# A change to a kernel

A Trainium2 kernel in raw Bass. Each change is traced through the code before it is run; then its result is given, and at the end why.

## The inputs

From the reference program:

~~~python
D_MODEL = 2048
BATCH = 1
SEQ = 512
DEPTH = 2
CHUNK = 64
Q_BLOCK = 128
PLE_DIM = 256
HEAD_DIM = 128
N_HEADS_FOX = D_MODEL // HEAD_DIM
EXPAND = 128
N_HEADS_HG = D_MODEL // EXPAND
HG_V_DIM = D_MODEL // N_HEADS_HG
EPS = 1e-6
NEG = -1e30
kernel_name = "fox_hgrn2_interleaved_sandwich_ple"
_drawn_inputs = setup_inputs
def setup_inputs(seed: int = 0) -> dict:
    key = jax.random.key(seed)
    ks = jax.random.split(key, 16)
    D, H = D_MODEL, N_HEADS_FOX
    n_fox = (DEPTH + 1) // 2
    n_hg = DEPTH // 2
    nrm = lambda k, shape, fan: jax.random.normal(k, shape, jnp.float32) * fan ** -0.5
    gain = lambda k, shape: 1.0 + 0.05 * jax.random.normal(k, shape, jnp.float32)
    return {
        "x": jax.random.normal(ks[0], (BATCH, SEQ, D), jnp.float32),
        "p": jax.random.normal(ks[1], (DEPTH, BATCH, SEQ, PLE_DIM), jnp.float32),
        "w_in_fox": nrm(ks[2], (n_fox, D, 4 * D + H), D),
        "b_f_fox": jax.random.uniform(ks[3], (n_fox, H), jnp.float32, 1.0, 4.0),
        "g_q_fox": gain(ks[4], (n_fox, HEAD_DIM)),
        "g_k_fox": gain(ks[5], (n_fox, HEAD_DIM)),
        "w_out_fox": nrm(ks[6], (n_fox, D, D), D),
        "w_in_hg": nrm(ks[7], (n_hg, D, 4 * D), D),
        "lb_logits": 0.1 * jax.random.normal(ks[8], (DEPTH, D), jnp.float32),
        "g_o_hg": gain(ks[9], (n_hg, HG_V_DIM)),
        "w_out_hg": nrm(ks[10], (n_hg, D, D), D),
        "pre_norm": gain(ks[11], (DEPTH, D)),
        "post_norm": gain(ks[12], (DEPTH, D)),
        "w_pe": nrm(ks[13], (DEPTH, PLE_DIM, D), PLE_DIM),
        "w_pg": nrm(ks[14], (DEPTH, D, D), D),
    }
def setup_inputs(seed=0):
    import zlib
    import numpy as np
    out = dict(_drawn_inputs(seed))
    spreads = {}
    factors = {'lb_logits': 8.0}
    for name, (base, spread) in spreads.items():
        noise = np.random.default_rng([zlib.crc32(name.encode()), seed]).standard_normal(out[name].shape)
        drawn = base * np.exp(spread * noise) if base else spread * noise
        out[name] = __import__('jax').numpy.asarray(drawn.astype(out[name].dtype))
    for name, factor in factors.items():
        out[name] = (out[name] * factor).astype(out[name].dtype)
    return out
~~~

## The kernel

This version passes the check below. Parts that the changes do not touch are left out, as marked.

~~~python
from contextlib import ExitStack
import concourse.bass as bass
from concourse import mybir
F32 = mybir.dt.float32
F32R = mybir.dt.float32r
U8 = mybir.dt.uint8
ALU = mybir.AluOpType
ACT = mybir.ActivationFunctionType
AX = mybir.AxisListType
P = 128
S = 512
D = 2048
KT = D // P
TB = S // P
H = D // P
PLE = 256
PK = PLE // P
EPS = 1e-6
NEG = -1e30
LEVELS = 7
UB = 8
UPT = KT // UB
PE_UNITS = PK * KT // UB
RAW, RING = 2, 4
NORM_LAG = 3
HI_AHEAD, LO_AHEAD = 3, 2
U_PE = 0
U_F = U_PE + 2 * PE_UNITS
U_FOX = U_F + UPT
U_OUT = [U_FOX + 4 * UPT * H, 0]
U_PG = [U_OUT[0] + UPT * KT, 0]
U_HG = U_PG[0] + UPT * KT
U_OUT[1] = U_HG + 4 * UPT * H
U_PG[1] = U_OUT[1] + UPT * KT
U_END = U_PG[1] + UPT * KT
T_PE = 0
T_F = T_PE + 2 * KT
T_FOX = T_F + 1
T_OUT = [T_FOX + 4 * H, 0]
T_PG = [T_OUT[0] + KT, 0]
T_HG = T_PG[0] + KT
T_OUT[1] = T_HG + 4 * H
T_PG[1] = T_OUT[1] + KT
N_HG = T_FOX + 4 * H
FOX_FILL = {0: [(0, 0, 8)], 1: [(1, 0, 4)], 3: [(1, 4, 8)], 4: [(2, 0, 7)], 5: [(3, 0, 2)], 6: [(3, 2, 5)],
            7: [(3, 5, 7)]}
HG_FILL = {0: [(0, 0, 3)], 1: [(0, 3, 6)], 2: [(0, 6, 8)], 3: [(1, 0, 3)], 4: [(1, 3, 6)], 5: [(1, 6, 8)],
           6: [(2, 0, 3)], 7: [(2, 3, 6)], 8: [(2, 6, 7), (3, 0, 1)], 9: [(3, 1, 4)], 10: [(3, 4, 6)], 12: [(3, 6, 7)]}
FOX_HI = {0: (0, 2, []), 1: (2, 8, [3]), 2: (8, 15, []), 3: (0, 0, [4]), 5: (0, 0, [5])}
FOX_LO = {0: (0, 2, []), 1: (2, 6, []), 2: (6, 9, []), 3: (9, 11, [2]), 4: (11, 15, [3]), 6: (0, 0, [4]),
          7: (0, 0, [5])}
HG_HI = {0: (0, 6, []), 1: (6, 10, [3]), 2: (10, 15, []), 3: (0, 0, [4]), 5: (0, 0, [5])}
HG_LO = {0: (0, 6, []), 1: (6, 8, [2]), 2: (8, 11, [3]), 3: (11, 15, []), 4: (0, 0, [4]), 5: (0, 0, [5])}
G_PRE, G_POST, G_LB, G_Q, G_K, G_O, G_ROWS = 0, 2 * KT, 4 * KT, 6 * KT, 6 * KT + 1, 6 * KT + 2, 6 * KT + 3
def trunk(nc, x, p, w_in_fox, b_f_fox, g_q_fox, g_k_fox, w_out_fox, w_in_hg, lb_logits, g_o_hg,
          w_out_hg, pre_norm, post_norm, w_pe, w_pg, c_ident, c_causal, c_levels, out):
    pe_scr = nc.dram_tensor("pe_scr", (2 * KT, P, S), F32, kind="Internal").ap()
    c_scr = nc.dram_tensor("c_scr", (H, S), F32, kind="Internal").ap()
    def rows_of(w):
        return w.rearrange("(k p) n -> p k n", p=P)
# ... lines 61 to 63 left out
    x_tok = x[0].rearrange("(t p) n -> p t n", p=P)
    out_tok = out[0].rearrange("(t p) n -> p t n", p=P)
    ctx = ExitStack()
    with ctx:
        def sb(name, shape, dt=F32):
            return ctx.enter_context(nc.sbuf_tensor(name, shape, dt))
        def sem(name):
            return ctx.enter_context(nc.semaphore(name))
        ctx.enter_context(nc.allow_non_contiguous_dma(reason="one column of forget biases"))
        hT = sb("hT", [P, KT, S])
        xhi = sb("xhi", [P, KT, S], F32R)
        xlo = sb("xlo", [P, KT, S], F32R)
        yT = sb("yT", [P, KT, S])
# ... lines 77 to 83 left out
        levels = sb("levels", [P, LEVELS, S // 2], U8)
        gcol = sb("gcol", [P, P])
# ... lines 86 to 88 left out
        eps_c, one_c, bf_c = small[:, 0:1], small[:, 1:2], small[:, 2:3]
        negm, rsum = small[:, 4:8], small[:, 8:12]
        work = sb("work", [P, 15 * S])
        def wk(i, n=1):
            return work[:, i * S:(i + n) * S]
        q_t, k_t, v_t, z_t, tz_t, vtok = wk(0), wk(1), wk(2), wk(3), wk(4), wk(14)
        sqq, sqk, ckb, ckm = wk(5), wk(6), wk(7), wk(8)
        prob, probT = work[:, 9 * S:9 * S + 1280], work[:, 9 * S + 1280:9 * S + 2560]
        prob_at = [0, 128, 384, 768]
        probT_at = [0, 512, 896, 1152]
        osq, f_t, tree, att, kst, st, o_t, tq_t = (wk(i) for i in range(5, 13))
        sq2, acc = [wk(5), wk(6)], wk(13)
        tg2, pe2, hout2, ostage2 = [wk(0), wk(1)], [wk(2), wk(3)], [wk(7), wk(8)], [wk(9), wk(10)]
        xstage = [wk(i) for i in range(4)]
        pstage = [wk(7, 2), wk(9, 2)]
        pe_tile = [wk(12), wk(4), wk(5), wk(6)]
        embed_banks = [0, 1, 4, 5]
        grow = wk(11)[:, 0:P]
        level_in = work[:, 11 * S + P:11 * S + P + LEVELS * P // 2]
        fl, fa, fc, fone = wk(7), wk(8), wk(9), wk(10)
        FR = slice(P - 32, P)
        bank = [ctx.enter_context(nc.psum_tensor(f"bank{i}", [P, S], F32)) for i in range(8)]
        w_loaded = [sem(f"w_loaded{i}") for i in range(RAW)]
        hi_done, lo_done, w_used = sem("hi_done"), sem("lo_done"), sem("w_used")
        embed_done, tile_out = sem("embed_done"), sem("tile_out")
        xhi_done, x_ready = sem("xhi_done"), sem("x_ready")
        acc_zero, sq_done, acc_step = sem("acc_zero"), sem("sq_done"), sem("acc_step")
        norm_done, norm_rms, norm_ready = sem("norm_done"), sem("norm_rms"), sem("norm_ready")
        y_ready, yo_ready, yn_ready, hn_ready = sem("y_ready"), sem("yo_ready"), sem("yn_ready"), sem("hn_ready")
        tg_ready, h_new = sem("tg_ready"), sem("h_new")
        gvec_in, const_in, const_set, bias_in = sem("gvec_in"), sem("const_in"), sem("const_set"), sem("bias_in")
        p_in = [sem("p_in0"), sem("p_in1")]
        pt_p, phi_done, p_ready = sem("p_turned"), sem("phi_done"), sem("p_ready")
        x_in = [sem(f"x_in{i}") for i in range(4)]
        x_turned, h_ready = sem("x_turned"), sem("h_ready")
        g_turned, g_ready = sem("g_turned"), sem("g_ready")
        lb_sem, lb_exp = sem("lb_step"), sem("lb_exp")
        pe_stored = [sem(f"pe_stored{i}") for i in range(4)]
# ... lines 127 to 143 left out
        v_step = sem("v_step")
        def wait(eng, s, value):
            if not (isinstance(value, int) and value <= 0):
                eng.wait_ge(s, value)
        def end_of(k):
            return 2 * UPT - 1 if isinstance(k, int) and k == 0 else UPT * k + UPT
        def loop(eng, first, last, body):
            with eng.Fori(first, last) as i:
                body(i)
        block = ctx.enter_context(nc.Block())
        @block.sync
        def _(sp):
            def load(u, i, per, src, k=UB):
                n = u + per * i
                if not isinstance(n, int) or n >= RAW:
                    sp.wait_ge(lo_done, n - RAW + 1)
                dst = raw[:, u % RAW, :].rearrange("p (k n) -> p k n", k=k)
                sp.dma_start(dst, src).then_inc(w_loaded[u % RAW], 16)
            def tile_units(u, i, per, w, col):
                for j in range(UPT):
                    load(u + j, i, per, w[:, UB * j:UB * (j + 1), bass.ds(col, P)])
# ... lines 165 to 176 left out
            def fox_head(n):
                for j in range(4):
                    tile_units(U_FOX + UPT * j, n - 1, 4 * UPT, wf, n * P + (j * D - P))
            def hg_head(n):
                for j, part in enumerate((2, 1, 0, 3)):
                    tile_units(U_HG + UPT * j, n - 1, 4 * UPT, wh, n * P + (part * D - P))
            def square(u, w):
                def pair(i):
                    for j in range(2):
                        tile_units(u + UPT * j, i, 2 * UPT, w, (2 * i + j) * P)
                for m in range(2 * UPT):
                    half, j = m // 2, m % 2
                    load(u + m, 0, 0, w[:, UB * half:UB * (half + 1), j * P:(j + 1) * P])
                loop(sp, 2, KT // 2 + 1, lambda i: pair(i - 1))
            loop(sp, 1, H + 1, fox_head)
            square(U_OUT[0], wo[0])
            square(U_PG[0], wg[0])
            loop(sp, 1, H + 1, hg_head)
            square(U_OUT[1], wo[1])
            square(U_PG[1], wg[1])
        @block.gpsimd
        def _(pool):
            for i in range(2):
                pool.dma_start(pstage[i].rearrange("p (t n) -> p t n", t=TB),
                               p[i, 0].rearrange("(t p) n -> p t n", p=P)).then_inc(p_in[i], 16)
            def load_x(i):
                for j in range(4):
                    if not isinstance(i, int):
                        pool.wait_ge(x_turned, 4 * i + j - 3)
                    pool.dma_start(xstage[j].rearrange("p (t n) -> p t n", t=TB),
                                   x_tok[:, :, bass.ds((4 * i + j) * P, P)]).then_inc(x_in[j], 16)
            load_x(0)
            for dst, src in ((causal[:, :], c_causal), (level_in, c_levels)):
                pool.dma_start(dst, src).then_inc(const_in, 16)
            pool.wait_ge(const_set, 1)
            pool.dma_start(bf_c[P - H:P, :], b_f_fox.rearrange("a h -> h a")).then_inc(bias_in, 16)
            loop(pool, 1, KT // 4, load_x)
            def store_pe(i):
                for j in range(4):
                    pool.wait_ge(tile_out, 4 * i + j + 1)
                    pool.dma_start(pe_scr[4 * i + j], pe_tile[j]).then_inc(pe_stored[j], 16)
            loop(pool, 0, KT // 2, store_pe)
            pool.wait_ge(f_cum, 1)
            pool.dma_start(c_scr, fc[P - H:P, :]).then_inc(c_stored, 16)
            pool.wait_ge(c_stored, 16)
            def decay_row(g):
                if not isinstance(g, int):
                    pool.wait_ge(negm_ready, TB * g)
                pool.dma_start(ckb, c_scr[bass.ds(g, 1), :].to_broadcast([P, S])).then_inc(ck_in, 16)
                pool.wait_ge(ck_in, 16 * g + 16)
                pool.tensor_tensor(ckm.rearrange("p (t n) -> p t n", t=TB),
                                   ckb.rearrange("p (t n) -> p t n", t=TB),
                                   causal[:, :].unsqueeze(1).to_broadcast([P, TB, P]),
                                   ALU.subtract).then_inc(ckm_ready, 1)
            pool.wait_ge(const_in, 32)
            pool.wait_ge(f_ln, 2)
            pool.wait_ge(cq_ready, 1)
            decay_row(0)
            loop(pool, 1, H, decay_row)
            for lay in range(2):
                def add_h(k, lay=lay):
                    pool.wait_ge(yn_ready, KT * lay + k + 1)
                    pool.tensor_tensor(hT[:, k], hT[:, k], yT[:, k], ALU.add).then_inc(hn_ready, 1)
                loop(pool, 0, KT, add_h)
                def load_pe(i, lay=lay):
                    for j in range(2):
                        if not isinstance(i, int):
                            pool.wait_ge(h_new, KT * lay + 2 * i + j - 1)
                        pool.dma_start(pe2[j], pe_scr[KT * lay + 2 * i + j]).then_inc(pe_in[j], 16)
                def store_out(i):
                    for j in range(2):
                        pool.wait_ge(out_staged, 2 * i + j + 1)
                        pool.dma_start(out_tok[:, :, bass.ds((2 * i + j) * P, P)],
                                       ostage2[j].rearrange("p (t n) -> p t n", t=TB)).then_inc(out_stored[j], 16)
                if lay == 0:
                    for j in range(4):
                        pool.wait_ge(pe_stored[j], 16 * (KT // 2))
                load_pe(0)
                if lay == 0:
                    loop(pool, 1, KT // 2, load_pe)
                else:
                    def turn(i):
                        load_pe(i)
                        store_out(i - 1)
# ... lines 261 to 265 left out
        def _(act):
            def split(u, i=0, per=0):
                n = u + per * i
                if isinstance(n, int) and n >= U_END:
                    return
                act.wait_ge(w_loaded[u % RAW], 16 * (u // RAW + 1) + (16 * per // RAW) * i)
                wait(act, w_used, n - RING + 1)
                act.activation(whi[:, u % RING].rearrange("p k n -> p (k n)"), raw[:, u % RAW, :],
                               ACT.Copy).then_inc(hi_done, 1)
            def split_x(src, scale_at=None, ready=None, base=0):
                def one(k):
                    if ready is not None:
                        act.wait_ge(ready, base + k + 1)
                    scale = 1.0 if scale_at is None else gcol[:, bass.ds(scale_at + k, 1)]
                    act.activation(xhi[:, k], src[:, k], ACT.Copy, scale=scale).then_inc(xhi_done, 1)
                loop(act, 0, KT, one)
            def split_y(lay, k):
                act.wait_ge(y_ready, KT * lay + k + 1)
                act.activation(xhi[:, k], yT[:, k], ACT.Copy).then_inc(xhi_done, 1)
            def token_rms(stage):
                act.wait_ge(norm_done, stage + 1)
                act.activation(rinv[:, :], bank[7][:, :], ACT.Sqrt, bias=eps_c, scale=1.0 / D).then_inc(norm_rms, 1)
            act.wait_ge(g_turned, 1)
            act.activation(gcol[:, 0:G_ROWS], bank[7][:, 0:G_ROWS], ACT.Copy).then_inc(g_ready, 1)
            for n in range(2 * PK):
                act.wait_ge(pt_p, n + 1)
                act.activation(xhi[:, KT - 2 * PK + n], bank[2 + n][:, :], ACT.Copy).then_inc(phi_done, 1)
            for u in range(HI_AHEAD):
                split(u)
            act.wait_ge(p_ready, 2 * PK)
            def take_x(i):
                for j in range(4):
                    k = 4 * i + j
                    act.wait_ge(x_turned, k + 1)
                    act.activation(hT[:, k], bank[2 + j % 2][:, :], ACT.Copy).then_inc(h_ready, 1)
                    wait(act, acc_step, k - 1)
                    act.activation(sq2[j % 2], bank[2 + j % 2][:, :], ACT.Square).then_inc(sq_done, 1)
            take_x(0)
            loop(act, 1, KT // 4, take_x)
            act.wait_ge(lb_sem, 2)
            act.activation(lbc[:, 0:2], lbc[:, 0:2], ACT.Exp).then_inc(lb_exp, 1)
            def pe_units(i):
                for j in range(PE_UNITS):
                    split(U_PE + j + HI_AHEAD, i, PE_UNITS)
            pe_units(0)
            token_rms(0)
            pe_units(1)
            act.wait_ge(w_used, U_F)
            act.wait_ge(h_ready, KT)
            split_x(hT, scale_at=G_PRE)
            for j in range(UPT):
                split(U_F + j + HI_AHEAD)
            act.wait_ge(f_pre, 1)
            act.activation(fa[FR, :], fl[FR, :], ACT.Abs).then_inc(f_exp, 1)
            act.wait_ge(f_exp, 1)
            act.activation(fa[FR, :], fa[FR, :], ACT.Exp, scale=-1.0).then_inc(f_exp, 1)
            act.wait_ge(f_exp, 2)
            act.activation(fa[FR, :], fa[FR, :], ACT.Ln, bias=one_c[FR, :]).then_inc(f_ln, 1)
            def fox_head(h, proj=True, attn=True, first=False, fill=None):
                g = h - 1
                for u in range(4 * UPT):
                    if proj:
                        split(U_FOX + u + HI_AHEAD, h, 4 * UPT)
                    elif fill is not None:
                        fill(u)
                    if first and u == 4:
                        act.wait_ge(f_turned, 1)
                        act.activation(cq[:, :, :], bank[6][:, 0:TB * 32].rearrange("p (t n) -> p t n", t=TB),
                                       ACT.Copy).then_inc(cq_ready, 1)
                        for n in range(4):
                            act.wait_ge(pe_stored[n], 16 * (KT // 2))
                    if attn and u == 0:
                        act.wait_ge(stats_done, 2 * g + 1)
                        act.activation(sqq, bank[2][:, :], ACT.Sqrt, bias=eps_c, scale=1.0 / P).then_inc(rms_ready, 1)
                        act.wait_ge(stats_done, 2 * g + 2)
                        act.activation(sqk, bank[3][:, :], ACT.Sqrt, bias=eps_c, scale=1.0 / P).then_inc(rms_ready, 1)
                    if attn and u == 2:
                        act.wait_ge(vt_done, g + 1)
                        act.activation(vtok, bank[4][:, :], ACT.Copy).then_inc(vtok_ready, 1)
                        act.wait_ge(tile_out, T_FOX + 4 * g + 4)
                        act.activation(tz_t, z_t, ACT.Tanh).then_inc(tz_ready, 1)
                    if attn and u == 4:
# ... lines 348 to 352 left out
                    if attn and u == 6:
# ... lines 354 to 356 left out
                        act.activation(probT[:, 1152:1280], bank[3][:, 384:512], ACT.Copy)
                        act.activation(probT[:, 896:1152], bank[4][:, 0:256], ACT.Copy).then_inc(pt_ready, 1)
                    if proj and u == 4:
                        act.wait_ge(tile_out, T_FOX + 4 * h + 1)
                        act.activation(sqq, q_t, ACT.Square).then_inc(sq_ready, 1)
                    if proj and u == 5:
                        act.wait_ge(tile_out, T_FOX + 4 * h + 2)
                        act.activation(sqk, k_t, ACT.Square).then_inc(sq_ready, 1)
            def hg_head(h, proj=True, attn=True, first=False, fill=None):
                g = h - 1
                for u in range(4 * UPT):
# ... lines 368 to 373 left out
                    if attn and u == 0:
                        act.wait_ge(hg_vt, g + 1)
                        act.activation(vtok, bank[4][:, :], ACT.Copy).then_inc(hg_vtok, 1)
                    if attn and u == 2:
                        act.wait_ge(tile_out, N_HG + 4 * g + 4)
                        act.activation(tz_t, z_t, ACT.Tanh).then_inc(hg_tz, 1)
                    if attn and u == 4:
                        act.wait_ge(kst_done, g + 1)
                        act.activation(kst[:, 0:3 * P], bank[4][:, 0:3 * P], ACT.Copy).then_inc(kst_ready, 1)
                    if proj and u == 5:
                        act.wait_ge(tile_out, N_HG + 4 * h + 2)
# ... lines 385 to 397 left out
                def fill(u, lay=lay):
                    first, last, units = (FOX_HI, HG_HI)[lay].get(u, (0, 0, []))
                    for k in range(first, last):
                        split_y(lay, k)
                    for m in units:
                        split(U_OUT[lay] + m)
# ... lines 404 to 407 left out
                def out_pair(i, lay=lay):
                    for j in range(2):
                        if not isinstance(i, int):
                            for m in range(UPT):
                                split(U_OUT[lay] + UPT * j + m + HI_AHEAD, i, 2 * UPT)
                        k = 2 * i + j
                        act.wait_ge(yo_ready, KT * lay + k + 1)
                        if not isinstance(i, int):
                            act.wait_ge(acc_step, KT * (2 * lay + 1) + k - 1)
                        act.activation(sq2[j], yT[:, k], ACT.Square).then_inc(sq_done, 1)
# ... lines 418 to 441 left out
                def stage_out(k, slot):
                    act.wait_ge(outT_done, k + 1)
                    if not isinstance(k, int):
                        if slot == 0:
                            act.wait_ge(out_stored[0], 8 * k)
                        else:
                            act.wait_ge(out_stored[1], 8 * k - 8)
                    elif k >= 2:
                        act.wait_ge(out_stored[slot], 16 * (k // 2))
                    act.activation(ostage2[slot], bank[2 + slot][:, :], ACT.Copy).then_inc(out_staged, 1)
# ... lines 452 to 462 left out
        def _(dve):
            steps = {"fixed": 0, "turn": None}
            def link(ins):
                ins.then_inc(v_step, 1)
                steps["fixed"] += 1
                turn = steps["turn"]
                dve.wait_ge(v_step, steps["fixed"] if turn is None else steps["fixed"] + turn)
            def linked_loop(first, last, links, body):
                start = steps["fixed"]
                with dve.Fori(first, last) as i:
                    steps["turn"] = links * (i - first)
                    body(i)
                    steps["turn"] = None
                assert steps["fixed"] == start + links, steps["fixed"] - start
                steps["fixed"] = start + links * (last - first)
            def split(u, i=0, per=0):
                n = u + per * i
                if isinstance(n, int) and n >= U_END:
                    return
                dve.wait_ge(hi_done, n + 1)
                wait(dve, w_used, n - RING + 1)
                dve.tensor_tensor(wlo[:, u % RING].rearrange("p k n -> p (k n)"), raw[:, u % RAW, :],
                                  whi[:, u % RING].rearrange("p k n -> p (k n)").bitcast(F32),
                                  ALU.subtract).then_inc(lo_done, 1)
            def split_one(stage, src, k):
                dve.wait_ge(xhi_done, KT * stage + k + 1)
                dve.tensor_tensor(xlo[:, k], src[:, k], xhi[:, k].bitcast(F32), ALU.subtract).then_inc(x_ready, 1)
            def split_scaled(stage, scale_at):
                def one(k):
                    dve.wait_ge(xhi_done, KT * stage + k + 1)
                    dve.scalar_tensor_tensor(xlo[:, k], hT[:, k], gcol[:, bass.ds(scale_at + k, 1)],
                                             xhi[:, k].bitcast(F32), ALU.mult, ALU.subtract).then_inc(x_ready, 1)
                loop(dve, 0, KT, one)
            def zero_acc():
                link(dve.memset(acc, 0.0))
            def add_square(k, stage, slot):
                dve.wait_ge(sq_done, KT * stage + k + 1)
                wait(dve, acc_step, KT * stage + k)
                dve.tensor_tensor(acc, acc, sq2[slot], ALU.add).then_inc(acc_step, 1)
            def token_rinv(stage):
                dve.wait_ge(norm_rms, stage + 1)
                dve.reciprocal(rinv[:, :], rinv[:, :]).then_inc(norm_ready, 1)
                dve.wait_ge(norm_ready, stage + 1)
            def take_tile(t0, used, dst, halve=False):
                dve.wait_ge(w_used, used)
                src = bank[t0 % 2][:, :]
                if halve:
                    dve.scalar_tensor_tensor(dst, src, 0.5, rinv[:, :], ALU.mult, ALU.mult).then_inc(tile_out, 1)
                else:
                    dve.tensor_tensor(dst, src, rinv[:, :], ALU.mult).then_inc(tile_out, 1)
            dve.memset(small[:, 2:3], 0.0)
            dve.memset(ones[:, :], 1.0).then_inc(const_set, 1)
            dve.memset(eps_c, EPS)
            dve.memset(one_c, 1.0)
            dve.memset(acc, 0.0)
            link(dve.memset(small[:, 3:4], 0.0))
            for n in range(2 * PK):
                dve.wait_ge(phi_done, n + 1)
                dve.tensor_tensor(xlo[:, KT - 2 * PK + n], bank[2 + n][:, :],
                                  xhi[:, KT - 2 * PK + n].bitcast(F32), ALU.subtract).then_inc(p_ready, 1)
            for u in range(LO_AHEAD):
                split(u)
            dve.wait_ge(g_ready, 1)
            link(dve.tensor_scalar(gcol[:, G_Q:G_Q + 1], gcol[:, G_Q:G_Q + 1], float(P) ** -0.5, None, ALU.mult))
            l0, l1 = gcol[:, G_LB:G_LB + KT], gcol[:, G_LB + KT:G_LB + 2 * KT]
            link(dve.tensor_tensor(lbc[:, 2], l0, l1, ALU.max))
            dve.tensor_tensor(lbc[:, 0], l0, lbc[:, 2], ALU.subtract).then_inc(lb_sem, 1)
            dve.tensor_tensor(lbc[:, 1], l1, lbc[:, 2], ALU.subtract).then_inc(lb_sem, 1)
            def take_squares(i):
                for j in range(4):
                    add_square(4 * i + j, 0, j % 2)
            take_squares(0)
            loop(dve, 1, KT // 4, take_squares)
            dve.wait_ge(const_in, 32)
            for t in range(TB):
                ins = dve.tensor_copy(levels[:, :, t * P // 2:(t + 1) * P // 2],
                                      level_in.rearrange("p (l n) -> p l n", l=LEVELS))
            link(ins)
            dve.wait_ge(lb_exp, 1)
            link(dve.tensor_tensor(lbc[:, 2], lbc[:, 0], lbc[:, 1], ALU.add))
            link(dve.reciprocal(lbc[:, 2], lbc[:, 2]))
            dve.tensor_tensor(lbc[:, 3], lbc[:, 0], lbc[:, 2], ALU.mult)
            link(dve.tensor_tensor(lbc[:, 5], lbc[:, 1], lbc[:, 2], ALU.mult))
            link(dve.tensor_tensor(lbc[:, 4], lbc[:, 3], lbc[:, 5], ALU.add))
            link(dve.tensor_tensor(lbc[:, 4], lbc[:, 4], lbc[:, 3], ALU.subtract))
            link(dve.tensor_scalar(lbc[:, 5], lbc[:, 4], -1.0, 1.0, ALU.mult, ALU.add))
            lower, upper = lbc[:, 4], lbc[:, 5]
            def pe_units(i):
                for j in range(PE_UNITS):
                    split(U_PE + j + LO_AHEAD, i, PE_UNITS)
                    for f in range(4):
                        if f < 3:
                            dve.wait_ge(embed_done, 3 * (PE_UNITS * i + j) + f + 1)
                        else:
                            dve.wait_ge(w_used, PE_UNITS * i + j + 1)
                        wait(dve, pe_stored[f], 16 * (PE_UNITS * i + j))
                        dve.tensor_copy(pe_tile[f], bank[embed_banks[f]][:, :]).then_inc(tile_out, 1)
            pe_units(0)
            token_rinv(0)
            pe_units(1)
            split_scaled(0, G_PRE)
            for j in range(UPT):
                split(U_F + j + LO_AHEAD)
            link(dve.memset(fone, 1.0))
            dve.wait_ge(w_used, U_F + UPT)
            dve.tensor_tensor(fl[FR, :], bank[T_F % 2][FR, :], rinv[FR, :], ALU.mult).then_inc(tile_out, 1)
            dve.wait_ge(tile_out, T_F + 1)
            dve.wait_ge(bias_in, 16)
            dve.tensor_scalar(fl[FR, :], fl[FR, :], bf_c[FR, :], None, ALU.add).then_inc(f_pre, 1)
            dve.wait_ge(f_ln, 1)
            dve.scalar_tensor_tensor(fl[FR, :], fl[FR, :], 0.0, fa[FR, :], ALU.min, ALU.subtract).then_inc(f_ln, 1)
            dve.wait_ge(f_ln, 2)
            dve.tensor_tensor_scan(fc[FR, :], fone[FR, :], fl[FR, :], 0.0, ALU.mult, ALU.add).then_inc(f_cum, 1)
            def fox_head(h, proj=True, attn=True, fill=None):
                g = h - 1
                for u in range(4 * UPT):
                    if proj:
                        split(U_FOX + u + LO_AHEAD, h, 4 * UPT)
# ... lines 581 to 584 left out
                    if attn and u in (0, 1):
                        r, t, gc = ((sqq, q_t, G_Q), (sqk, k_t, G_K))[u]
                        dve.wait_ge(rms_ready, 2 * g + u + 1)
                        link(dve.reciprocal(r, r))
                        dve.scalar_tensor_tensor(t, t, gcol[:, gc:gc + 1], r, ALU.mult, ALU.mult).then_inc(qk_ready, 1)
                    if attn and u == 2:
                        dve.wait_ge(tz_ready, g + 1)
                        dve.scalar_tensor_tensor(tz_t, tz_t, 1.0, z_t, ALU.add, ALU.mult).then_inc(zs_ready, 1)
                    if attn and u == 3:
                        dve.wait_ge(scores_done, g + 1)
                    if proj and u == 3:
                        take_tile(T_FOX, U_FOX + 4 * UPT * h + 1 * UPT, q_t)
                    if attn and u == 3:
# ... lines 598 to 608 left out
                        for t in range(TB):
                            dve.tensor_reduce(negm[:, t:t + 1], prob[:, prob_at[t]:prob_at[t] + (t + 1) * P],
                                              AX.X, ALU.max, negate=True).then_inc(negm_ready, 1)
                    if proj and u == 4:
                        take_tile(T_FOX + 1, U_FOX + 4 * UPT * h + 2 * UPT, k_t)
# ... lines 614 to 622 left out
                    if attn and u == 7:
                        dve.wait_ge(pv_done, g + 1)
                        dve.wait_ge(zs_ready, g + 1)
                        dve.tensor_tensor(yT[:, g], bank[5][:, :], tz_t, ALU.mult).then_inc(y_ready, 1)
            def score_of(t):
                return {0: bank[6][:, 384:512], 1: bank[7][:, 0:256], 2: bank[6][:, 0:384], 3: bank[5][:, :]}[t]
            def pairs(tile, n):
                return tile.rearrange("p (b e n) -> p b e n", e=2, n=n)
            def tree_of(lv):
                if lv == 0:
                    return f_t
                at = S - (S >> (lv - 1))
                return tree[:, at:at + (S >> lv)]
# ... lines 636 to 711 left out
            for lay, (head, links) in enumerate(((fox_head, 4), (hg_head, 6))):
# ... lines 713 to 717 left out
                def fill(u, lay=lay):
                    first, last, units = (FOX_LO, HG_LO)[lay].get(u, (0, 0, []))
                    for k in range(first, last):
                        split_one(3 * lay + 1, yT, k)
                    for m in units:
                        split(U_OUT[lay] + m)
# ... lines 724 to 726 left out
                def out_pair(i, lay=lay):
                    for j in range(2):
                        k = 2 * i + j
                        if not isinstance(i, int):
                            for m in range(UPT):
                                split(U_OUT[lay] + UPT * j + m + LO_AHEAD, i, 2 * UPT)
                        dve.wait_ge(w_used, U_OUT[lay] + end_of(k))
                        dve.tensor_copy(yT[:, k], bank[T_OUT[lay] % 2 ^ j][:, :]).then_inc(yo_ready, 1)
                        add_square(k, 2 * lay + 1, j)
# ... lines 736 to 740 left out
                def scale_y(k, lay=lay):
                    dve.scalar_tensor_tensor(yT[:, k], yT[:, k], gcol[:, bass.ds(G_POST + KT * lay + k, 1)],
                                             rinv[:, :], ALU.mult, ALU.mult).then_inc(yn_ready, 1)
                def scale_and_split(k, lay=lay):
                    scale_y(k)
                    split_one(3 * lay + 2, hT, k - NORM_LAG)
# ... lines 747 to 755 left out
                def gate_pair(i, lay=lay):
                    for j in range(2):
# ... lines 758 to 766 left out
                        dst = hout2[j] if lay else hT[:, k]
                        dve.scalar_tensor_tensor(dst, tg2[j], 0.5, hT[:, k], ALU.mult, ALU.add).then_inc(h_new, 1)
                        if lay == 0:
                            add_square(k, 2, j)
# ... lines 771 to 779 left out
        def _(pe):
            def product(dst, u, b, k, first, last):
                hi, lo = whi[:, u % RING, b], wlo[:, u % RING, b]
                pe.matmul(dst, hi, xhi[:, k], start=first, stop=False)
                pe.matmul(dst, hi, xlo[:, k], start=False, stop=False)
                return pe.matmul(dst, lo, xhi[:, k], start=False, stop=last)
            def unit(u, i, per, t0, t, half, freed=tile_out, stage=None, mid=None):
                pe.wait_ge(lo_done, u + per * i + 1)
                if half == 0:
                    wait(pe, freed, t - 1)
                for b in range(UB):
                    k = UB * half + b
                    if stage is not None:
                        pe.wait_ge(x_ready, KT * stage + k + 1)
                    ins = product(bank[t0 % 2][:, :], u, b, k, k == 0, k == KT - 1)
                    if b == UB // 2 - 1 and mid is not None:
                        mid()
                ins.then_inc(w_used, 1)
            def piece(u0, t0, stage, m, first, last):
                half, j = m // 2, m % 2
                if first == 0:
                    pe.wait_ge(lo_done, u0 + m + 1)
                for b in range(first, last):
                    k = UB * half + b
                    pe.wait_ge(x_ready, KT * stage + k + 1)
                    ins = product(bank[(t0 + j) % 2][:, :], u0 + m, b, k, k == 0, k == KT - 1)
                    if b == UB - 1:
                        ins.then_inc(w_used, 1)
            def turn(dst, src, n, ins=None):
                for t in range(n):
                    ins = pe.transpose(dst[:, t * P:(t + 1) * P], src[:, t * P:(t + 1) * P], ident[:, :])
                return ins
            def sum_squares(stage):
                pe.wait_ge(acc_step, KT * (stage + 1))
                pe.matmul(bank[7][:, :], ones[:, :], acc, start=True, stop=True).then_inc(norm_done, 1)
            pe.wait_ge(gvec_in, 112)
            pe.transpose(bank[7][:, 0:G_ROWS], grow[0:G_ROWS, :], ident[0:G_ROWS, 0:G_ROWS]).then_inc(g_turned, 1)
            for i in range(2):
                pe.wait_ge(p_in[i], 16)
                for k in range(PK):
                    for t in range(TB):
                        at = t * PLE + k * P
                        ins = pe.transpose(bank[2 + PK * i + k][:, t * P:(t + 1) * P],
                                           pstage[i][:, at:at + P], ident[:, :])
                    ins.then_inc(pt_p, 1)
            pe.wait_ge(p_ready, 2 * PK)
            def turn_x(i):
                for j in range(4):
                    k = 4 * i + j
                    pe.wait_ge(x_in[j], 16 * i + 16)
                    wait(pe, sq_done, k - 1)
                    turn(bank[2 + j % 2], xstage[j], TB).then_inc(x_turned, 1)
            turn_x(0)
            loop(pe, 1, KT // 4, turn_x)
            def embed(i):
                for j in range(PE_UNITS):
                    u = U_PE + j
                    pe.wait_ge(lo_done, u + PE_UNITS * i + 1)
                    for f in range(4):
                        n = 4 * j + f
                        wait(pe, tile_out, KT * i + n - 3)
                        for k in range(PK):
                            at = KT - 2 * PK + PK * i + k
                            ins = product(bank[embed_banks[f]][:, :], u, 4 * k + f, at, k == 0, k == PK - 1)
                        ins.then_inc(embed_done if f < 3 else w_used, 1)
            embed(0)
            sum_squares(0)
            embed(1)
            for half in range(UPT):
                unit(U_F + half, 0, 0, T_F, T_F, half, stage=0)
            def turn_c():
                pe.wait_ge(f_cum, 1)
                for t in range(TB):
                    ins = pe.transpose(bank[6][:, 32 * t:32 * (t + 1)], fc[FR, t * P:(t + 1) * P], ident[FR, FR])
                ins.then_inc(f_turned, 1)
            def fox_head(h, proj=True, attn=True, first=False, fill=None):
                g = h - 1
                for u in range(4 * UPT):
                    if attn and u == 0:
                        pe.wait_ge(tile_out, T_FOX + 4 * g + 3)
                        turn(bank[4], v_t, TB).then_inc(vt_done, 1)
                        for n, sq in enumerate((sqq, sqk)):
                            pe.wait_ge(sq_ready, 2 * g + n + 1)
                            pe.matmul(bank[2 + n][:, :], ones[:, :], sq, start=True, stop=True).then_inc(stats_done, 1)
                    if proj:
                        j = u // UPT
# ... lines 866 to 870 left out
                    if attn and u == 2:
                        pe.wait_ge(qk_ready, 2 * g + 2)
                        pe.wait_ge(tile_out, T_FOX + 4 * g + 4)
                        for t in range(TB):
                            n = (t + 1) * P
# ... lines 876 to 889 left out
                    if attn and u == 6:
# ... lines 891 to 896 left out
                        ins.then_inc(pv_done, 1)
            def hg_head(h, proj=True, attn=True, first=False, fill=None):
                g = h - 1
                def level(lv):
                    n = 1 << lv
                    pe.wait_ge(level_ready, (LEVELS + 1) * g + lv + 1)
                    if lv >= 2:
                        pe.wait_ge(att_ready, LEVELS * g + lv - 1)
                    for t in range(TB):
                        rhs = q_t[:, t * P:(t + 1) * P].rearrange("p (b e n) -> p b e n", e=2, n=n)[:, :, 1]
                        dst = bank[2 + lv % 2][:, t * P // 2:(t + 1) * P // 2].rearrange("p (b n) -> p b n", n=n)
                        ins = pe.matmul(dst, k_t[:, t * P:(t + 1) * P], rhs, start=True, stop=True)
                    ins.then_inc(level_done, 1)
                def slot(n):
                    if n == 0:
                        pe.wait_ge(tile_out, N_HG + 4 * g + 1)
                        turn(bank[4], v_t, TB).then_inc(hg_vt, 1)
                        pe.wait_ge(hg_qk, g + 1)
                        for t in range(TB):
# ... lines 916 to 960 left out
                def fill(n, lay=lay):
                    for m, b0, b1 in (FOX_FILL, HG_FILL)[lay].get(n, []):
                        if (m, b0) == (1, 0):
                            pe.wait_ge(tile_out, (T_FOX, N_HG)[lay] + 4 * H)
                        piece(U_OUT[lay], T_OUT[lay], 3 * lay + 1, m, b0, b1)
# ... lines 966 to 968 left out
                def out_pair(i, lay=lay):
                    for j in range(2):
                        for half in range(UPT):
                            unit(U_OUT[lay] + UPT * j + half, i, 2 * UPT, T_OUT[lay] + j,
                                 2 * i + j + KT * lay, half, freed=yo_ready)
# ... lines 974 to 979 left out
                def gate_pair(i, lay=lay):
                    for j in range(2):
                        k = 2 * i + j
                        for half in range(UPT):
                            unit(U_PG[lay] + UPT * j + half, i, 2 * UPT, T_PG[lay] + j,
                                 k + KT * lay, half, freed=tg_ready)
                            if lay:
                                if isinstance(i, int) and j == 0:
                                    turn_out(half, half)
                                elif half == 0:
                                    turn_out(k - 1, 1 - j)
                def turn_out(k, slot):
                    pe.wait_ge(h_new, KT + k + 1)
                    wait(pe, out_staged, k - 1)
                    turn(bank[2 + slot], hout2[slot], TB).then_inc(outT_done, 1)
# ... lines 995 to 1000 left out
_INS = ["x", "p", "w_in_fox", "b_f_fox", "g_q_fox", "g_k_fox", "w_out_fox", "w_in_hg", "lb_logits", "g_o_hg",
        "w_out_hg", "pre_norm", "post_norm", "w_pe", "w_pg"]
def kernel(**inputs):
# ... lines 1004 to 1009 left out
    levels = _np.zeros((P, LEVELS, P // 2), _np.float32)
# ... lines 1011 to 1018 left out
    for name in _INS + list(consts):
        a = consts[name] if name in consts else _np.ascontiguousarray(inputs[name])
        arrays[f"in_{name}_dram"] = a
        args.append(nc.dram_tensor(f"in_{name}_dram", a.shape, _mybir.dt.from_np(a.dtype), kind="ExternalInput").ap())
    args.append(nc.dram_tensor("out_0_dram", (1, S, D), _mybir.dt.float32, kind="ExternalOutput").ap())
# ... lines 1024 to 1027 left out
~~~

## The check

Each version is built for the chip and then run in the instruction-level simulator with its race detector on. The run must end, and the outputs must be finite and agree with the reference within bounds. A version can fail by a data race, a semaphore race, a deadlock, NaN or inf, wrong values, a read of memory that it has not written, or a refusal by the build. The simulator fills memory that was never written with NaN and refuses most reads of bytes that still belong to an earlier tile.

## Change 1, to the kernel above

~~~diff
--- before.py
+++ after.py
@@ -101,7 +101,7 @@
         tg2, pe2, hout2, ostage2 = [wk(0), wk(1)], [wk(2), wk(3)], [wk(7), wk(8)], [wk(9), wk(10)]
         xstage = [wk(i) for i in range(4)]
         pstage = [wk(7, 2), wk(9, 2)]
-        pe_tile = [wk(12), wk(4), wk(5), wk(6)]
+        pe_tile = [wk(12), wk(4), wk(14), wk(7)]
         embed_banks = [0, 1, 4, 5]
         grow = wk(11)[:, 0:P]
         level_in = work[:, 11 * S + P:11 * S + P + LEVELS * P // 2]
@@ -199,23 +199,27 @@
             for i in range(2):
                 pool.dma_start(pstage[i].rearrange("p (t n) -> p t n", t=TB),
                                p[i, 0].rearrange("(t p) n -> p t n", p=P)).then_inc(p_in[i], 16)
-            def load_x(i):
-                for j in range(4):
-                    if not isinstance(i, int):
-                        pool.wait_ge(x_turned, 4 * i + j - 3)
-                    pool.dma_start(xstage[j].rearrange("p (t n) -> p t n", t=TB),
-                                   x_tok[:, :, bass.ds((4 * i + j) * P, P)]).then_inc(x_in[j], 16)
-            load_x(0)
+            def load_x(k, slot):
+                if not (isinstance(k, int) and k < 4):
+                    pool.wait_ge(x_turned, k - 3)
+                pool.dma_start(xstage[slot].rearrange("p (t n) -> p t n", t=TB),
+                               x_tok[:, :, bass.ds(k * P, P)]).then_inc(x_in[slot], 16)
+            for k in range(4):
+                load_x(k, k)
             for dst, src in ((causal[:, :], c_causal), (level_in, c_levels)):
                 pool.dma_start(dst, src).then_inc(const_in, 16)
             pool.wait_ge(const_set, 1)
             pool.dma_start(bf_c[P - H:P, :], b_f_fox.rearrange("a h -> h a")).then_inc(bias_in, 16)
-            loop(pool, 1, KT // 4, load_x)
-            def store_pe(i):
-                for j in range(4):
-                    pool.wait_ge(tile_out, 4 * i + j + 1)
-                    pool.dma_start(pe_scr[4 * i + j], pe_tile[j]).then_inc(pe_stored[j], 16)
-            loop(pool, 0, KT // 2, store_pe)
+            def embed_unit(i, j, loads=True):
+                if loads:
+                    for m in range(2):
+                        load_x(4 * i + 2 * j + m + 4, 2 * j + m)
+                for f in range(4):
+                    pool.wait_ge(tile_out, 8 * i + 4 * j + f + 1)
+                    pool.dma_start(pe_scr[8 * i + 4 * j + f], pe_tile[f]).then_inc(pe_stored[f], 16)
+            for i in range(PE_UNITS):
+                for j in range(2):
+                    embed_unit(i, j, loads=i < PE_UNITS - 1)
             pool.wait_ge(f_cum, 1)
             pool.dma_start(c_scr, fc[P - H:P, :]).then_inc(c_stored, 16)
             pool.wait_ge(c_stored, 16)
@@ -293,28 +297,29 @@
             for u in range(HI_AHEAD):
                 split(u)
             act.wait_ge(p_ready, 2 * PK)
-            def take_x(i):
-                for j in range(4):
-                    k = 4 * i + j
-                    act.wait_ge(x_turned, k + 1)
-                    act.activation(hT[:, k], bank[2 + j % 2][:, :], ACT.Copy).then_inc(h_ready, 1)
-                    wait(act, acc_step, k - 1)
-                    act.activation(sq2[j % 2], bank[2 + j % 2][:, :], ACT.Square).then_inc(sq_done, 1)
-            take_x(0)
-            loop(act, 1, KT // 4, take_x)
+            def take_x(k, slot):
+                act.wait_ge(x_turned, k + 1)
+                act.activation(hT[:, k], bank[2 + slot][:, :], ACT.Copy).then_inc(h_ready, 1)
+                wait(act, acc_step, k - 1)
+                act.activation(sq2[slot], bank[2 + slot][:, :], ACT.Square).then_inc(sq_done, 1)
+            def split_h(k):
+                act.wait_ge(h_ready, k + 1)
+                act.activation(xhi[:, k], hT[:, k], ACT.Copy,
+                               scale=gcol[:, G_PRE + k:G_PRE + k + 1]).then_inc(xhi_done, 1)
             act.wait_ge(lb_sem, 2)
             act.activation(lbc[:, 0:2], lbc[:, 0:2], ACT.Exp).then_inc(lb_exp, 1)
-            def pe_units(i):
-                for j in range(PE_UNITS):
-                    split(U_PE + j + HI_AHEAD, i, PE_UNITS)
-            pe_units(0)
+            for u in range(2 * PE_UNITS):
+                split(U_PE + u + HI_AHEAD)
+                for slot in range(2):
+                    take_x(2 * u + slot, slot)
+                split_h(u)
+            for k in range(2 * PE_UNITS, KT):
+                if k == KT - 2 * PK:
+                    act.wait_ge(w_used, U_F)
+                split_h(k)
+            split(U_F + HI_AHEAD)
             token_rms(0)
-            pe_units(1)
-            act.wait_ge(w_used, U_F)
-            act.wait_ge(h_ready, KT)
-            split_x(hT, scale_at=G_PRE)
-            for j in range(UPT):
-                split(U_F + j + HI_AHEAD)
+            split(U_F + 1 + HI_AHEAD)
             act.wait_ge(f_pre, 1)
             act.activation(fa[FR, :], fl[FR, :], ACT.Abs).then_inc(f_exp, 1)
             act.wait_ge(f_exp, 1)
@@ -528,16 +533,6 @@
             link(dve.tensor_tensor(lbc[:, 2], l0, l1, ALU.max))
             dve.tensor_tensor(lbc[:, 0], l0, lbc[:, 2], ALU.subtract).then_inc(lb_sem, 1)
             dve.tensor_tensor(lbc[:, 1], l1, lbc[:, 2], ALU.subtract).then_inc(lb_sem, 1)
-            def take_squares(i):
-                for j in range(4):
-                    add_square(4 * i + j, 0, j % 2)
-            take_squares(0)
-            loop(dve, 1, KT // 4, take_squares)
-            dve.wait_ge(const_in, 32)
-            for t in range(TB):
-                ins = dve.tensor_copy(levels[:, :, t * P // 2:(t + 1) * P // 2],
-                                      level_in.rearrange("p (l n) -> p l n", l=LEVELS))
-            link(ins)
             dve.wait_ge(lb_exp, 1)
             link(dve.tensor_tensor(lbc[:, 2], lbc[:, 0], lbc[:, 1], ALU.add))
             link(dve.reciprocal(lbc[:, 2], lbc[:, 2]))
@@ -547,22 +542,36 @@
             link(dve.tensor_tensor(lbc[:, 4], lbc[:, 4], lbc[:, 3], ALU.subtract))
             link(dve.tensor_scalar(lbc[:, 5], lbc[:, 4], -1.0, 1.0, ALU.mult, ALU.add))
             lower, upper = lbc[:, 4], lbc[:, 5]
-            def pe_units(i):
-                for j in range(PE_UNITS):
-                    split(U_PE + j + LO_AHEAD, i, PE_UNITS)
-                    for f in range(4):
-                        if f < 3:
-                            dve.wait_ge(embed_done, 3 * (PE_UNITS * i + j) + f + 1)
-                        else:
-                            dve.wait_ge(w_used, PE_UNITS * i + j + 1)
-                        wait(dve, pe_stored[f], 16 * (PE_UNITS * i + j))
-                        dve.tensor_copy(pe_tile[f], bank[embed_banks[f]][:, :]).then_inc(tile_out, 1)
-            pe_units(0)
+            def split_h(k):
+                dve.wait_ge(xhi_done, k + 1)
+                dve.scalar_tensor_tensor(xlo[:, k], hT[:, k], gcol[:, G_PRE + k:G_PRE + k + 1],
+                                         xhi[:, k].bitcast(F32), ALU.mult, ALU.subtract).then_inc(x_ready, 1)
+            for u in range(2 * PE_UNITS):
+                split(U_PE + u + LO_AHEAD)
+                for f in range(4):
+                    if f < 3:
+                        dve.wait_ge(embed_done, 3 * u + f + 1)
+                    else:
+                        dve.wait_ge(w_used, u + 1)
+                    wait(dve, pe_stored[f], 16 * u)
+                    dve.tensor_copy(pe_tile[f], bank[embed_banks[f]][:, :]).then_inc(tile_out, 1)
+                    if f == 1 and u:
+                        add_square(2 * u - 1, 0, 1)
+                    if f == 3:
+                        add_square(2 * u, 0, 0)
+                split_h(u)
+            add_square(KT - 1, 0, 1)
+            for k in range(2 * PE_UNITS, KT):
+                split_h(k)
+            split(U_F + LO_AHEAD)
             token_rinv(0)
-            pe_units(1)
-            split_scaled(0, G_PRE)
-            for j in range(UPT):
-                split(U_F + j + LO_AHEAD)
+            split(U_F + 1 + LO_AHEAD)
+            dve.wait_ge(const_in, 32)
+            for t in range(TB):
+                ins = dve.tensor_copy(levels[:, :, t * P // 2:(t + 1) * P // 2],
+                                      level_in.rearrange("p (l n) -> p l n", l=LEVELS))
+            link(ins)
+            dve.wait_ge(pe_stored[3], 16 * 2 * PE_UNITS)
             link(dve.memset(fone, 1.0))
             dve.wait_ge(w_used, U_F + UPT)
             dve.tensor_tensor(fl[FR, :], bank[T_F % 2][FR, :], rinv[FR, :], ALU.mult).then_inc(tile_out, 1)
@@ -823,30 +832,24 @@
                                            pstage[i][:, at:at + P], ident[:, :])
                     ins.then_inc(pt_p, 1)
             pe.wait_ge(p_ready, 2 * PK)
-            def turn_x(i):
-                for j in range(4):
-                    k = 4 * i + j
-                    pe.wait_ge(x_in[j], 16 * i + 16)
-                    wait(pe, sq_done, k - 1)
-                    turn(bank[2 + j % 2], xstage[j], TB).then_inc(x_turned, 1)
-            turn_x(0)
-            loop(pe, 1, KT // 4, turn_x)
-            def embed(i):
-                for j in range(PE_UNITS):
-                    u = U_PE + j
-                    pe.wait_ge(lo_done, u + PE_UNITS * i + 1)
-                    for f in range(4):
-                        n = 4 * j + f
-                        wait(pe, tile_out, KT * i + n - 3)
-                        for k in range(PK):
-                            at = KT - 2 * PK + PK * i + k
-                            ins = product(bank[embed_banks[f]][:, :], u, 4 * k + f, at, k == 0, k == PK - 1)
-                        ins.then_inc(embed_done if f < 3 else w_used, 1)
-            embed(0)
+            def turn_x(k):
+                pe.wait_ge(x_in[k % 4], 16 * (k // 4) + 16)
+                wait(pe, sq_done, k - 1)
+                turn(bank[2 + k % 2], xstage[k % 4], TB).then_inc(x_turned, 1)
+            for u in range(2 * PE_UNITS):
+                i, j = u // PE_UNITS, u % PE_UNITS
+                pe.wait_ge(lo_done, u + 1)
+                for f in range(4):
+                    wait(pe, tile_out, 4 * u + f - 3)
+                    for k in range(PK):
+                        at = KT - 2 * PK + PK * i + k
+                        ins = product(bank[embed_banks[f]][:, :], u, 4 * k + f, at, k == 0, k == PK - 1)
+                    ins.then_inc(embed_done if f < 3 else w_used, 1)
+                    if f % 2:
+                        turn_x(2 * u + f // 2)
+            unit(U_F, 0, 0, T_F, T_F, 0, stage=0)
             sum_squares(0)
-            embed(1)
-            for half in range(UPT):
-                unit(U_F + half, 0, 0, T_F, T_F, half, stage=0)
+            unit(U_F + 1, 0, 0, T_F, T_F, 1, stage=0)
             def turn_c():
                 pe.wait_ge(f_cum, 1)
                 for t in range(TB):
~~~

### Trace

1. The diff in order.
- `pe_tile` slots 2 and 3 move from wk(5), wk(6) to wk(14), wk(7).
- Pool: `load_x(k, slot)` handles one tile; `embed_unit` mixes x loads 4..15 with 32 stores to `pe_scr`. Semaphores: x_turned, x_in, tile_out, pe_stored.
- ACT: `take_x` and a new `split_h` are interleaved with the weight splits; `token_rms(0)` sits between splits 11 and 12. Touched: hT, sq2, xhi, banks 2, 3 and 7.
- DVE: the squares loop and the levels copy leave their old place. Unit u now has a split, four tile copies, squares and `split_h(u)`. Levels are copied later, and a wait on `pe_stored[3]` is added.
- PE: two x transposes per embed unit; `sum_squares(0)` between the two U_F units.

2. Constants: PE_UNITS = 2*16/8 = 4, UPT = 2, U_F = 8, T_F = 32, KT = 16. There are 8 embed units and 32 tiles, so `pe_stored[f]` ends at 8*16 = 128. The new wait is 16*2*4 = 128, which matches.

3. Do the new `pe_tile` slots collide with other users? wk(7) is half of `pstage[0]`. PE's transposes of it come before any embed unit, and DVE first writes wk(7) after `w_used` >= 1, a later in-order matmul. Next, `fl` is wk(7), written by DVE after `pe_stored[3]` >= 128, so the last store has read it. `ckb` is also wk(7); Pool writes it after `f_cum`, which follows that same DVE wait. wk(14) is `vtok`. ACT writes it only with attn, after the `first and u == 4` block has waited for all four `pe_stored`. sq2 stays at wk(5), wk(6), now apart from pe_tile, which the overlap of squares and embedding needs. Some loads on SP are left out; the printed names put only `grow` and `level_in` in wk(11).

4. Pool indices. For e = 2i+j, loads are k = 2e+4 and 2e+5 in slots 2j and 2j+1, equal to k % 4. e=0: 4, 5 after x_turned 1, 2. e=3: 10, 11 after 7, 8. e=5 is the last: 14, 15 after 11, 12. Each wait covers the transpose of tile k-4, the slot's last reader. PE waits `x_in[k % 4]` for 16*(k//4)+16, which gives 16, 32, 48, 64; each slot receives four loads. The next load on a slot waits for a turn that itself waited on the prior count, so increments cannot mix. Stores use 8i+4j+f = 4e+f with tile_out 4e+f+1, ending at 31 and 32.

5. Could Pool's new order starve DVE? DVE in unit u waits `pe_stored[f]` for 16u, so it needs store unit u-1. That needs loads gated on x_turned 2u, raised by PE in unit u-1 after f=3, and tiles up to 4u, from DVE unit u-1. Neither needs DVE unit u. PE unit u reads x tiles 2u, 2u+1, loaded at e = u-2. No cycle there.

6. Squares. PE `turn_x(k)` needs sq_done k-1, so bank 2+k%2 was last read for tile k-2. ACT `take_x(k)` needs acc_step k-1, so sq2[k%2] has been added for k-2. DVE order: u=0 adds 0; u=1 adds 1, 2; u=7 adds 13, 14; then 15. Slots follow parity.
 Trip u=0: PE turns 0 and 1, ACT squares both with waits at or below 0, DVE adds 0 at f=3.
 Trip u=4: PE turns 8 on sq_done 7. ACT takes 8 on acc_step 7, reached in DVE unit 3. ACT takes 9 on acc_step 8, which is add 7 at DVE f=1, before DVE asks for anything from `take_x(9)`. DVE f=3 needs sq_done 9, tile 8 alone.
 Trip u=7: turn 15 needs sq_done 14, from unit 6. The circle among PE, ACT and DVE stays open.

7. Weight pipeline. ACT in unit u splits n=u+3: w_used u, and load u+3, which waits lo_done u+2, DVE's split in its unit u-1. DVE in unit u splits u+2: hi_done u+3, from ACT unit u-1, and w_used u-1. PE unit u needs lo_done u+1. At the start, ACT splits 0..2; load 2 needs lo_done 1, which DVE supplies after its p work. ACT then waits lb_sem 2, raised by DVE before `lb_exp`; DVE needs `g_ready` there, raised earlier.

8. The tail order looked suspicious: does `token_rms(0)` block a needed split? ACT split 11 needs lo_done 10 (DVE unit 7) and w_used 8. DVE split 10 needs hi_done 11 and precedes `token_rinv(0)`. PE's first U_F unit needs lo_done 9, tile_out 31 and x_ready 8, all available; then acc_step 16 gives norm_done. ACT split 12 needs lo_done 11 and w_used 9; DVE split 11 needs hi_done 12. All are met. PE's second unit needs lo_done 10 and x_ready 16. Bank 0 was last read for tile 28, covered by tile_out 31; bank 7 is separate.

9. `split_h` writes xhi[:, u] for u=0..7 while PE reads entries 12..15 for p. Does it ever overwrite those? Entries 8..11 are also clear of p, and at k=12 ACT waits `w_used` U_F=8, the last embed matmul. DVE's xlo writes follow through xhi_done. h_ready u+1 is raised within unit u since 2u+2 >= u+1, and DVE reads hT behind xhi_done. All split_h counts run 1..16.

10. Is gcol visible when ACT first uses it as scale? ACT wrote it with g_ready, DVE waited g_ready before lb_sem, and ACT waits lb_sem 2, so completion is ordered. This matters, because the Trainium skill (VectorE: DVE Perf Modes) reports a ScalarE accumulator output used as the next op's `scale` reading stale without a semaphore. DVE's G_Q write is column 96, outside columns 0..15.

11. Embed PSUM: tile 4u+f waits tile_out 4u+f-3, the earlier reader of that bank. DVE waits embed_done 3u+f+1 or w_used u+1, matching three increments and one. Banks 4, 5, and 2, 3, held p; `p_ready` 4 closes them. No engine pair shares a bank unordered, which the Trainium skill (PSUM) says would collide.

12. The levels copy moved later: const_in 32 still precedes it, and `link` orders it before later DVE writes to wk(11). It lies ahead of the head loops. The v_step count follows program order, so moving one link keeps its targets. The acc memset is followed by links before `add_square(0)`, and each add waits the previous acc_step.

13. New operands are 128-partition SBUF or PSUM accesses with [P,1] scales, legal for ACT and DVE, and both DVE inputs start at partition 0. Buffer growth is nil. Parts of fox_head and the SP setup are left out and are not relied on.

14. No fault follows from the printed lines. The riskiest new access is wk(7) as pe_tile[3], closed against `fl` by `dve.wait_ge(pe_stored[3], 16 * 2 * PE_UNITS)`; next is xhi[:, 12], closed by `act.wait_ge(w_used, U_F)`. The forecast is a pass.

Verdict before the run: it passes the check (chance of passing: 91 in 100).

### Result

The version failed with a data race.

~~~text
RaceCondition: Single-core race (core 0)
WRITE(work) without proper synchronization with prior op WRITE(work) that updates const_in to 32, but this WRITE only waited on const_in >= 0. The prior op is SDMA packets on SWDGE queue 0 (qPoolDynamic) engines 0,1,2,3,4,5,6,7,8,9,10,11,12,13,14,15 (#7 on engine 0).
Prior Instruction I-464 :  PL DMACopy out=[dt.float32@work_set+5760:[[7680, 128], [1, 448]]] in=[dt.float32@in_c_levels_dram_set:[[448, 128], [1, 448]]] queue=qPoolDynamic mode=Copy oob_is_err=True cce_op=AluOpType.bypass single_packet=False ant_dge_precooked=False  update:S[const_in]+=16
Current Instruction I-1725 : DVE TensorCopy wait:S[embed_done]>=1 out=[dt.float32@work_set+6144:[[7680, 128], [1, 512]]] in=[dt.float32@bank0_set:[[512, 128], [1, 512]]]  update:S[tile_out]++1
  Fi
~~~

## Trying a fix

The earlier write is Pool's `level_in` DMA: it starts at column 11*512+128 = 5760 and is 7*64 = 448 wide, so it ends before 6208. The current write is DVE's tile copy in unit 0, f=0 (`embed_done` >= 1), into `pe_tile[0]` = `wk(12)`, columns 6144 to 6655. They share 64 columns, 6144 to 6207. The change moved `dve.wait_ge(const_in, 32)` and the levels copy behind the embed loop, so nothing orders the DMA before this write, and the late copy would read tile data. With the DMA and both buffers left where they are, a repair must supply both the wait and the read of `level_in` before the first `wk(12)` write; a wait alone would leave wrong levels. Moving the block ahead of the loop does both without touching the interleaving. The new slots `wk(14)` and `wk(7)` do not overlap `level_in`.

~~~diff
--- before.py
+++ after.py
@@ -534,4 +534,9 @@
             dve.tensor_tensor(lbc[:, 0], l0, lbc[:, 2], ALU.subtract).then_inc(lb_sem, 1)
             dve.tensor_tensor(lbc[:, 1], l1, lbc[:, 2], ALU.subtract).then_inc(lb_sem, 1)
+            dve.wait_ge(const_in, 32)
+            for t in range(TB):
+                ins = dve.tensor_copy(levels[:, :, t * P // 2:(t + 1) * P // 2],
+                                      level_in.rearrange("p (l n) -> p l n", l=LEVELS))
+            link(ins)
             dve.wait_ge(lb_exp, 1)
             link(dve.tensor_tensor(lbc[:, 2], lbc[:, 0], lbc[:, 1], ALU.add))
@@ -567,9 +572,4 @@
             token_rinv(0)
             split(U_F + 1 + LO_AHEAD)
-            dve.wait_ge(const_in, 32)
-            for t in range(TB):
-                ins = dve.tensor_copy(levels[:, :, t * P // 2:(t + 1) * P // 2],
-                                      level_in.rearrange("p (l n) -> p l n", l=LEVELS))
-            link(ins)
             dve.wait_ge(pe_stored[3], 16 * 2 * PE_UNITS)
             link(dve.memset(fone, 1.0))
~~~

DVE now sees `const_in` at 32 and finishes reading `level_in`, by `link`, before `pe_tile[0]` is written. Pool issues both constant DMAs before its first wait, so no circle arises, and the number of links is unchanged. No space is added. The remaining risk is a second fault hidden behind this early one, in the interleaved squares or the reuse of `wk(7)` and `wk(14)`; the printed waits appear to cover those, so a pass is likely. Chance of passing: 90 in 100.

The patched version passed the check.

The run confirms that restoring the wait and the copy ahead of the first tile write is enough for the check; the patched version was not run on a chip. The patch cures the fault. It gives up the late place of the levels copy and keeps the rest of the change. Another place, not tried, is `pe_tile[0]`: `wk(8)` would serve if DVE also waited for `pe_stored[0]` before `f_pre`, since ACT then writes `fa` there.

## Why change 1 failed

The shared columns hold the last of the seven 64-wide level masks. In the passing kernel DVE ran `dve.wait_ge(const_in, 32)`, the `levels` copies and `link(ins)` before `pe_units(0)`, so the masks had landed and been read before the first tile. The deciding rule comes from the Trainium skill (DMA: Bandwidth & Descriptors): a DMA's data has landed only at its full completion count.

A chip would be harmed too. The code shows that even with the DMA finished early, eight tiles overwrite the last mask before `levels` copies it; a late DMA could damage tile 0 as well (neither run).

The trace in hindsight. Step 12 went wrong. It says that "const_in 32 still precedes it, and `link` orders it before later DVE writes to wk(11)". It checked what follows the moved copy, but not the tile writes that the copy had been moved past. It also assumed that `level_in` stays inside wk(11). Step 3 made the same assumption with "the printed names put only `grow` and `level_in` in wk(11)", and checked only the two changed entries of `pe_tile`, not `wk(12)`. That sentence is also false about names: the printed `osq, f_t, tree, att, kst, st, o_t, tq_t = (wk(i) for i in range(5, 13))` puts `o_t` in wk(11) and `tq_t` in wk(12).

The sum could be done from the printed lines. Listing what the wait had guarded at its old place would have led to `pe_tile[0]`.

Step 14 therefore ranked the wrong accesses and forecast a pass. The semaphore counts in steps 2 and 4 to 8 hold on recount, and the patched version passed with them unchanged.

To carry over. When a wait and the copy behind it move later past writes to a shared work buffer, compute the start and end column of the copy's source and compare them with every buffer written in between, unchanged ones included.
